# A change to a kernel

A Trainium2 kernel in raw Bass. Each change is traced through the code before it is run; then its result is given, and at the end why.

## The inputs

From the reference program:

~~~python
D_MODEL = 1024
BATCH = 1
SEQ = 1024
DEPTH = 1
HEAD_DIM = 64
SWA_Q_HEADS = 8
SWA_KV_HEADS = 2
SWA_GROUP = SWA_Q_HEADS // SWA_KV_HEADS
WINDOW = 128
FOX_HEADS = 4
MLA_HEADS = 4
MLA_Q_RANK = 256
MLA_KV_RANK = 128
MLA_NOPE_DIM = 64
MLA_ROPE_DIM = 32
MLA_V_DIM = 64
ROPE_THETA = 10000.0
REL_BUCKETS = 32
REL_MAX_DIST = 128
D_FF = 2816
CONV_WIDTH = 3
Q_BLOCK = 128
EPS = 1e-6
NEG_INF = -1e30
SWA_WIDTH = SWA_Q_HEADS * HEAD_DIM
FOX_WIDTH = FOX_HEADS * HEAD_DIM
MLA_WIDTH = MLA_HEADS * MLA_V_DIM
MIX_WIDTH = SWA_WIDTH + FOX_WIDTH + MLA_WIDTH
SWA_COLS = (SWA_Q_HEADS + 2 * SWA_KV_HEADS) * HEAD_DIM
FOX_COLS = 3 * FOX_HEADS * HEAD_DIM + FOX_HEADS
MLA_COLS = MLA_Q_RANK + MLA_KV_RANK + MLA_ROPE_DIM
IN_COLS = SWA_COLS + FOX_COLS + MLA_COLS
MLA_QK_DIM = MLA_NOPE_DIM + MLA_ROPE_DIM
GRID_W = 64
CTX_LEN = 256
N_HEADS = 8
N_KV_HEADS = 2
GQA_GROUP = N_HEADS // N_KV_HEADS
ATT_WIDTH = N_HEADS * HEAD_DIM
KV_WIDTH = N_KV_HEADS * HEAD_DIM
CONV_GROUPS = 8
def setup_inputs(seed=0):
    out = dict(first_inputs(seed))
    for name, value in second_inputs(seed + 1).items():
        if name != "x":
            out[name + "_2"] = value
    return out
def setup_inputs(seed=0):
    import zlib
    import numpy as np
    out = dict(_drawn_inputs(seed))
    spreads = {}
    factors = {'swa_sinks': 7.949,
     'conv_b': 3.275,
     'ctx_2': 6.707,
     'c_ctx_2': 3.308,
     'b_ada_2': 7.706,
     'sink_2': 8.0,
     'g_ffn_2': 5.123}
    for name, (base, spread) in spreads.items():
        noise = np.random.default_rng([zlib.crc32(name.encode()), seed]).standard_normal(out[name].shape)
        drawn = base * np.exp(spread * noise) if base else spread * noise
        out[name] = __import__('jax').numpy.asarray(drawn.astype(out[name].dtype))
    for name, factor in factors.items():
        out[name] = (out[name] * factor).astype(out[name].dtype)
    return out
~~~

## The kernel

This version passes the check below. Parts that the changes do not touch are left out, as marked.

~~~python
import math
from contextlib import ExitStack
import numpy as np
import concourse.bass as bass
from concourse import mybir
F32 = mybir.dt.float32
F32R = mybir.dt.float32r
BF16 = mybir.dt.bfloat16
U32 = mybir.dt.uint32
ALU = mybir.AluOpType
ACT = mybir.ActivationFunctionType
AX_X = mybir.AxisListType.X
P = 128
S = 1024
D = 1024
KT = D // P
NT = S // P
HALF = 512
# ... lines 19 to 25 left out
FT = FF // P
CTX = 256
NE = 16
CAP = 2 * S // NE
PARTS = 3 * KT
RING = 4
ROW = D + NE
ADA = 3 * D // 2
ITEM = 2048
COLS = {}
# ... lines 36 to 48 left out
def bass_two_blocks(nc, T):
    with ExitStack() as ctx:
        def sem(name):
            return ctx.enter_context(nc.semaphore(name))
        def split_views(*parts):
            out, at = [], 0
            with ExitStack() as early:
                for name, kb, shape in parts:
                    if kb * 256 > at:
                        early.enter_context(nc.sbuf_tensor(f"before_{name}", [P, kb * 256 - at], F32))
# ... lines 59 to 73 left out
        cols = ctx.enter_context(nc.sbuf_tensor("cols", [P, NCOLS], F32))
        const = ctx.enter_context(nc.sbuf_tensor("const", [P, NCONST], F32))
        tiny = ctx.enter_context(nc.sbuf_tensor("tiny", [P, 480], F32))
        maskbf = ctx.enter_context(nc.sbuf_tensor("maskbf", [P, 3, P], BF16))
        ps = ctx.enter_context(nc.psum_tensor("ps", [P, 8, 512], F32))
        def view(kb, n):
            at = int(kb * 256)
            a = int(kb >= 96)
            return arena[a][:, at - a * 96 * 256:at - a * 96 * 256 + n]
        def view3(kb, a, b):
            return view(kb, a * b).rearrange("p (a b) -> p a b", a=a)
        def col(name, j=0, n=1):
            return cols[:, COLS[name][0] + j:COLS[name][0] + j + n]
        def con(name):
            return const[:, CONST[name][0]:CONST[name][0] + CONST[name][1]]
        def bank(b, n=512):
            return ps[:, b, 0:n]
        def banks(b, n):
            return ps[:, b:b + (n + 511) // 512, :].rearrange("p a b -> p (a b)")[:, 0:n]
        slot = [view(8 * s, ITEM) for s in range(12)]
# ... lines 94 to 96 left out
        xT = view3(96, KT, S)
# ... lines 98 to 153 left out
        tok = [view(34, ROW), view(38.5, ROW)]
# ... lines 155 to 159 left out
        hT = view3(144, KT, S)
        posbf = view(140, 512)[0:NE].bitcast(BF16)
        wr = view(32, KT * NE).rearrange("p (k e) -> p k e", k=KT)
        cntj = view(192, S)
        xs = [view(96, ROW), view(100.5, ROW)]
        sgate = view(114, S)
        actx = view(118, S)
# ... lines 167 to 173 stand in the diff
        mod = tiny[:, 128:208].rearrange("p (a b) -> p a b", b=2)
        scT = tiny[:, 208:224].rearrange("p (k b) -> p k b", b=2)
        gsc = tiny[:, 224:248].rearrange("p (a b) -> p a b", b=8)
        sinkB = tiny[:, 248:264].rearrange("p (a b) -> p a b", b=8)
        epst = tiny[:, 264:265]
        nmax = tiny[:, 266:270]
        den = tiny[:, 270:274]
        rec = tiny[:, 278:282]
        vpad = tiny[:, 282:286]
# ... lines 183 to 189 stand in the diff
        idxu = tiny[:, 376:392].bitcast(U32)
        idxs = [tiny[:, 392 + b:393 + b].bitcast(U32) for b in range(2)]
        odxs = [tiny[:, 440 + b:441 + b].bitcast(U32) for b in range(2)]
        gslot = [tiny[:, 396 + b:397 + b] for b in range(2)]
        fss = tiny[:, 400:408]
        apad = tiny[:, 442:454]
        sden = tiny[:, 456:460]
# ... lines 197 to 214 left out
        wl = [sem(f"slot{s}_loaded") for s in range(12)]
        s_ehi = sem("expert_weight_high_ready")
        s_elo = sem("expert_weight_low_ready")
# ... lines 218 to 229 left out
        s_rte = sem("row_tile_evacuated")
        s_rt = sem("root_done")
        s_dg = sem("inverse_root_on_diagonal")
        s_bc = sem("inverse_root_broadcast")
        s_rs = sem("inverse_root_ready")
        s_h = sem("normalised")
        s_hb = sem("shifted")
        s_zn = sem("branch_scaled")
        s_x = sem("residual_added")
# ... lines 239 to 307 left out
        s_aff = sem("affinity_done")
        s_tkst = [sem("rows_stored0"), sem("rows_stored1")]
        s_at = sem("affinity_transposed")
# ... lines 311 to 316 stand in the diff
        s_g2e = sem("gate2_ready")
        s_gat = [sem("gathered0"), sem("gathered1")]
        s_yf = sem("expert_output_free")
# ... lines 320 to 342 left out
        class Chain:
            def __init__(self, eng, s):
                self.eng, self.s, self.base, self.k = eng, s, 0, 0
            def mark(self, ins):
                ins.then_inc(self.s, 1)
                self.k += 1
            def need(self):
                self.eng.wait_ge(self.s, self.base + self.k)
            def link(self, ins):
                self.mark(ins)
                self.need()
            def enter(self, it, per):
                self.static, self.per = self.base + self.k, per
                self.base, self.k = it * per + self.static, 0
            def leave(self, n):
# ... lines 358 to 364 stand in the diff
        T_V, T_IN, T_UQ, T_UKV, T_LV, T_MT, T_OUT, T_DN = 0, 4, 17, 21, 25, 29, 37, 45
        T_IA, T_IB, T_V2, T_CV, T_AT, T_OUT2 = 53, 56, 59, 60, 72, 76
        IN2 = (0, 1, 2, 0, 1, 2, 3, 4, 5, 6, 7, 8)
        G_OUT, G_UP, G_DN, G_IN2, G_OUT2 = 0, (8, 41), (30, 63), 74, 86
        W_UP, W_DN = (0, 2 * FT + FT - 1), (2 * FT, 4 * FT + FT - 1)
        def in2_used(i):
            return tps, 2 * T_IA + i + 1 if i < 12 else 2 * (T_CV + i - 12) + 2
        def parts_used(ph, half, g, q):
# ... lines 373 to 378 stand in the diff
            return PARTS * e + (KT + i)
        def expert_items(e, last):
            turn = [(1, e), (2, e)] if last else [(1, e), (0, e + 1), (2, e)]
            return [(j * KT + k, 4 * n + k // 2, k % 2, ee) for j, (n, ee) in enumerate(turn) for k in range(KT)]
        @block.sync
        def _(sp):
            sp.dma_start(cols[:], T["cols"]).then_inc(par, 16)
            sp.dma_start(const[:], T["const"]).then_inc(par, 16)
            sp.dma_start(fbias[0:4], T["forget_bias"].rearrange("a (h o) -> (a h) o", o=1)).then_inc(par, 16)
            sp.dma_start(sinkB[:, 0, :], T["swa_sinks"].to_broadcast([P, 8])).then_inc(par, 16)
            sp.dma_start(sinkB[:, 1, :], T["sink_2"].to_broadcast([P, 8])).then_inc(par, 16)
            sp.dma_start(relb, T["rel_bias"]).then_inc(par, 16)
            sp.dma_start(onehot, T["onehot"]).then_inc(par, 16)
            sp.dma_start(extm, T["extmask"]).then_inc(par, 16)
            for i in range(4):
                sp.dma_start(xT[:, 2 * i:2 * i + 2, :], T["xT"][:, 2 * i:2 * i + 2, :]).then_inc(xl[i], 16)
# ... lines 395 to 397 left out
            sp.dma_start(wv, T["w_in_v"]).then_inc(extra, 16)
            for i in range(7):
                if i == 2:
# ... lines 401 to 407 left out
                    sp.dma_start(mflip, bass.AP(ext_d, 0, [[1, P], [384, 8], [1, 256]])).then_inc(s_bias, 16)
                    sp.dma_start(rope1[64:96], T["rope1"]).then_inc(s_rope, 16)
# ... lines 410 to 412 left out
                sp.dma_start(slot[i % 2][:, 0:n], T["w_in"][:, i * ITEM:i * ITEM + n]).then_inc(wl[i % 2], 16)
            sp.dma_start(wuq, T["w_uq"]).then_inc(s_lat, 16)
            sp.dma_start(wukv, T["w_ukv"]).then_inc(s_lat, 16)
# ... lines 416 to 420 left out
            def stream(g0, n, src):
                if g0 < 2:
                    for g in range(2):
                        sp.dma_start(slot[g], src[:, g, :]).then_inc(s_wl[g], 16)
# ... lines 425 to 427 left out
                with sp.Fori(0, n // 2) as m:
                    for c in range(2):
                        sp.wait_ge(s_wlo, 4 * m + 2 * (g0 + c) - 2)
                        sp.dma_start(slot[(g0 + c) % 2], two[:, m, c, :]).then_inc(s_wl[(g0 + c) % 2], 16)
                if n % 2:
                    sp.wait_ge(s_wlo, 2 * (g0 + n - 1) - 2)
                    sp.dma_start(slot[(g0 + n - 1) % 2], src[:, n - 1, :]).then_inc(s_wl[(g0 + n - 1) % 2], 16)
            out1 = T["w_out"].rearrange("p (g n) -> p g n", n=ITEM)
            for g in range(KT):
                if g >= 2:
                    sp.wait_ge(s_wlo, 2 * (G_OUT + g) - 2)
                sp.dma_start(slot[g % 2], out1[:, g % (KT // 2), :]).then_inc(s_wl[g % 2], 16)
                if g == 1:
                    sp.wait_ge(s_S, U_ATT2)
                    sp.dma_start(xT, T["xT"]).then_inc(xld, 16)
            up0 = T["w_up"].rearrange("p (g n) -> p g n", n=ITEM)
            for g in range(2):
                sp.wait_ge(s_wlo, 2 * (G_UP[0] + g) - 2)
                sp.dma_start(slot[g], up0[:, g, :]).then_inc(s_wl[g], 16)
            for half in range(2):
# ... lines 448 to 452 left out
                for g in range(FT // 2):
                    sp.wait_ge(s_wlo, 2 * (G_DN[half] + g) - 2)
                    sp.dma_start(slot[(G_DN[half] + g) % 2], down[:, g, :]).then_inc(s_wl[(G_DN[half] + g) % 2], 16)
                    if half:
                        if g == 3:
                            sp.wait_ge(s_act, 2 * FT + 1)
                            sp.dma_start(ctxT, T["ctxT"]).then_inc(s_cl, 16)
# ... lines 460 to 468 left out
            for g, src in enumerate(IN2):
# ... lines 470 to 472 left out
                sp.dma_start(slot[g % 2], in2[:, src, :]).then_inc(s_wl[g % 2], 16)
                if g == 0:
                    sp.wait_ge(s_alo, 2 * FT)
                    sp.dma_start(rope2, T["rope2"]).then_inc(s_rp, 16)
            out2 = T["w_out2"].rearrange("p (g n) -> p g n", n=ITEM)
            def store_row(j):
                h, t = row_tile(j)
                sp.wait_ge(s_rte, j + 1)
                dst, n = (h_d, ROW) if h else (acc_d, D)
                sp.dma_start(dst[t * P:(t + 1) * P, :], tok[j % 2][:, 0:n]).then_inc(s_tkst[j % 2], 16)
            for g in range(KT):
                sp.wait_ge(s_wlo, 2 * (G_OUT2 + g) - 2)
                sp.dma_start(slot[(G_OUT2 + g) % 2], out2[:, g % (KT // 2), :]).then_inc(s_wl[(G_OUT2 + g) % 2], 16)
                if g == 1:
                    sp.wait_ge(tps, 2 * T_OUT2)
                    sp.dma_start(wr, T["w_router_2"][0].rearrange("(k p) e -> p k e", p=P)).then_inc(s_late, 16)
                if g == KT - 2:
                    store_row(0)
# ... lines 491 to 515 stand in the diff
                expert_weights(0, e + 2, expert_item(e, KT))
                expert_weights(2, e + 1, expert_item(e, 2 * KT))
            for n in (1, 2):
                expert_weights(n, NE - 1, expert_item(NE - 2, (n - 1) * 2 * KT))
            sp.wait_ge(s_elo, expert_item(NE - 2, 2 * KT))
# ... lines 521 to 524 left out
            for i in range(NT):
                sp.wait_ge(s_fo, i + 1)
                sp.dma_start(T["out"][0, i * P:(i + 1) * P, :], fin[i]).then_inc(s_out, 16)
# ... lines 528 to 530 left out
        def _(pe):
# ... lines 532 to 534 left out
            def mean(i):
                pe.wait_ge(s_ssq, i + 1)
                for t in range(NORM_N[i] // P):
                    m = pe.matmul(ps[:, NORM_PS[i], t:t + 1], NORM_AT[i][1][:, t * P:(t + 1) * P], con("mean")[:, 0:1], start=True, stop=True)
                m.then_inc(s_stat, 1)
            def spread(i):
                pe.wait_ge(s_dg, i + 1)
                for t in range(NORM_N[i] // P):
                    m = pe.matmul(ps[:, NORM_PS[i] + t // 4, (t % 4) * P:(t % 4 + 1) * P], con("mean"), NORM_AT[i][0][0][:, t * P:(t + 1) * P], start=True, stop=True)
                m.then_inc(s_bc, 1)
# ... lines 545 to 562 left out
            def loaded(ph, s, j):
                pe.wait_ge(wl[s], j * 16 + 16 * (loads_before(ph, s) + 1))
# ... lines 565 to 730 left out
            def output_part(i, between={}):
                t, h, half = T_OUT + i // 2, i % 2, i // KT
                pe.wait_ge(s_wlo, 2 * G_OUT + i + 1)
                tile_free(t, h)
                for k in range(KT):
                    if k in between:
                        between[k]()
                    ks = slice(k * HALF, (k + 1) * HALF)
                    m = passes(ps[:, 2 * (t % 2) + h, :], h, k, m_hi[:, half, ks], m_lo[:, half, ks], k == 0, k == KT - 1)
                m.then_inc(tps, 1)
            for i in range(KT):
                output_part(i)
            output_part(KT, {5: lambda: mean(3)})
# ... lines 744 to 751 stand in the diff
                    pe.wait_ge(s_wlo, 2 * g + (2 * G_UP[half] + q + 1))
                    if q == 0:
                        pe.wait_ge(s_uv, g + (half * FT + 1))
                    for k in range(KT):
                        if q == 0 and isinstance(g, int) and g == 0:
# ... lines 757 to 897 left out
            def output_part2(i, between={}):
# ... lines 899 to 905 left out
                    hi, lo = (o_hi, o_lo) if k < 4 else (c_hi, c_lo)
                    m = passes(ps[:, 2 * (t % 2) + h, :], h, k, hi[:, k % 4, hs], lo[:, k % 4, hs], k == 0, k == KT - 1)
# ... lines 908 to 920 stand in the diff
                    m = pe.matmul(ps[0:NE, 7, :], wr[:, k, :], hT[:, k, half * HALF:(half + 1) * HALF], start=(k == 0), stop=(k == KT - 1))
                m.then_inc(s_lgT, 1)
# ... lines 923 to 930 left out
            output_part2(KT, {4: lambda: mean(12)})
            output_part2(KT + 1, {2: lambda: spread(12)})
            for i in range(2):
                output_part2(KT + 2 + i, {1: lambda: row_turn(2 * i), 5: lambda: row_turn(2 * i + 1)})
            output_part2(KT + 4, {0: lambda: logits(0), 6: lambda: logit_rows(0)})
# ... lines 936 to 947 stand in the diff
            row_turn(11)
            pe.wait_ge(s_aff, 2)
# ... lines 950 to 952 left out
            pe.wait_ge(s_rte, 8)
# ... lines 954 to 957 left out
                row_turn(j)
            pe.wait_ge(s_sb, 1)
# ... lines 960 to 979 stand in the diff
                pe.wait_ge(s_elo, n + 1)
                for c in range(2):
                    w, out = slice(c * 512, (c + 1) * 512), ps[:, bank + c, :]
# ... lines 983 to 986 left out
            def turn_rows(e, b):
                pe.wait_ge(s_gat[b], 8 * e + (16 - 8 * b))
# ... lines 989 to 994 left out
            def expert(e, b, last=False):
# ... lines 996 to 1022 left out
        def _(act_e):
            ac = Chain(act_e, ach)
            sqn = [0, 0]
            def squares(i, src, ready, between={}):
                sqs, sm, _ = NORM_AT[i]
                n = NORM_N[i]
                for k in range(NORM_K[i]):
                    if k in between:
                        between[k]()
                    for w in (ready(k) or ()):
                        act_e.wait_ge(*w)
                    if k >= 3:
                        act_e.wait_ge(s_add, sqn[1] + k - 2)
                    act_e.activation(sm[:, 0:n] if k == 0 else sqs[k % 2][:, 0:n], src(k), ACT.Square).then_inc(s_sq, 1)
                sqn[1] += NORM_K[i] - 1
# ... lines 1038 to 1041 left out
            def spread(i):
                act_e.wait_ge(s_bc, i + 1)
                act_e.activation(NORM_AT[i][2][:, 0:NORM_N[i]], banks(NORM_PS[i], NORM_N[i]), ACT.Copy).then_inc(s_rs, 1)
# ... lines 1045 to 1119 left out
            def exps(n, g, cols_of, src, probs=probs, layer=None):
                for u in range(n):
# ... lines 1122 to 1132 left out
                    act_e.activation(probs[u % 2][:, 0:w], src(u), ACT.Exp, bias=nmax[:, c:c + 1], accum_out=den[:, c:c + 1]).then_inc(s_exp, 1)
# ... lines 1134 to 1140 left out
            for j in range(2):
                c, w = groups[j]
                with act_e.Fori(0, CH // 2) as m:
                    exps(8, m * 8 + (U_DENSE + 32 * j), lambda u: (u + 1) * P, lambda u: banks(2 * (u % 2), (u + 1) * P))
                    act_e.wait_ge(s_o, U_DENSE + 32 * j)
                    for i in range(2):
                        act_e.activation(gsq[i][:, 0:w], mixed[:, bass.ds(2 * m + i, 1), c:c + w].rearrange("p a c -> p (a c)"), ACT.Square,
                                         accum_out=gss[:, bass.ds(2 * m + i, 1), j:j + 1].rearrange("p a c -> p (a c)"))
# ... lines 1149 to 1152 left out
            def weight_high(gg, c, q, free):
                act_e.wait_ge(s_wl[c], 8 * gg + (16 - 8 * c))
                act_e.wait_ge(*free)
                act_e.activation(w_hi[:, q, :], slot[c][:, q * D:(q + 1) * D], ACT.Copy).then_inc(s_whi, 1)
            def gated_high(half, k, q, free):
                act_e.wait_ge(s_act, k + (half * FT + 2))
                act_e.wait_ge(*free)
                act_e.activation(a_hi[:, q, :], act[:, k, :], ACT.Copy).then_inc(s_ahi, 1)
# ... lines 1161 to 1163 left out
            for j, (c, w) in enumerate(groups):
                act_e.activation(grs[:, :, j:j + 1], gss[:, :, j:j + 1], ACT.Sqrt, bias=epst, scale=1.0 / w).then_inc(s_gq, 1)
            act_e.wait_ge(s_gr, 1)
            for i in range(NT):
                act_e.activation(mixed[:, i, 0:512], mixed[:, i, 0:512], ACT.Copy, scale=grs[:, i, 0:1]).then_inc(s_gna, 1)
            for k in range(KT):
                g = T_MT + k
                act_e.wait_ge(tps, 2 * g + 2)
                act_e.activation(m_hi[:, :, k * HALF:(k + 1) * HALF], banks(2 * (g % 4), S).rearrange("p (a b) -> p a b", a=2), ACT.Copy, scale=col("group", k)).then_inc(eva, 1)
# ... lines 1173 to 1175 left out
            def even_or_odd_part(i):
                act_e.wait_ge(tps, 2 * T_OUT + i + 1)
                act_e.activation(zT[i // KT][:, i % KT, :], ps[:, b1(T_OUT + i // 2) - 1 + i % 2, :], ACT.Copy).then_inc(eva if i % 2 else evv, 1)
            def next_part(i):
                if i >= KT or i % 2:
                    even_or_odd_part(i)
                if i != KT - 1:
                    output_high(i + 2)
            squares(3, lambda k: zT[0][:, k, :], lambda k: [(eva if k % 2 else evv, T_OUT + k // 2 + 1)], {k: (lambda k=k: next_part(k)) for k in range(KT)})
            output_high(KT + 1)
# ... lines 1186 to 1193 stand in the diff
            part_at = {1: lambda: next_part(KT + 5), 5: lambda: next_part(KT + 6)}
            for k in range(KT):
                act_e.wait_ge(s_fn, k + 1)
                act_e.activation(h_hi[:, k, :], sq[k % 2][:, 0:HALF], ACT.Copy).then_inc(s_hhi, 1)
# ... lines 1198 to 1202 left out
            for half in range(2):
                p0 = half * FT
                sl = G_UP[half] % 2
                def conv(j, bs=(0, 1)):
                    for b in bs:
# ... lines 1208 to 1211 left out
                        for q in range(2):
                            t = 2 * j + (q * FT + b)
                            act_e.activation(convy[b][q], ps[:, 2 * b + q, :], ACT.Identity, bias=cols[:, bass.ds(t + COLS["conv_b"][0], 1)],
                                             scale=cols[:, bass.ds(t + (COLS["conv_w"][0] + 2 * 2 * FT), 1)]).then_inc(s_ua, 1)
# ... lines 1216 to 1240 left out
                def first_half_high(k):
                    act_e.wait_ge(s_h, 27 + k + 1)
                    act_e.activation(h_hi[:, k, :], sq[k % 2][:, 0:HALF], ACT.Identity, bias=mod[:, k, 0:1]).then_inc(s_hb, 1)
# ... lines 1244 to 1296 left out
            act_e.activation(vc[:, :, :], ps[:, 5, 0:2 * P].rearrange("p (a b) -> p a b", a=2), ACT.Copy).then_inc(s_cxe, 1)
# ... lines 1298 to 1302 left out
            for t in range(12):
                input_high(t + 14)
                act_e.wait_ge(evv, T_CV + t + 1)
                act_e.activation(apad[:, t:t + 1], epst, ACT.Copy).then_inc(eva, 1)
# ... lines 1307 to 1312 left out
            for k in range(4):
                g = T_AT + k
                act_e.wait_ge(tps, 2 * g + 2)
                act_e.activation(o_hi[:, k, :], banks(2 * (g % 4), S), ACT.Copy).then_inc(eva, 1)
# ... lines 1317 to 1322 left out
            def logits_copied(half):
                act_e.wait_ge(s_lgT, half + 1)
                act_e.activation(lgT[:, half * HALF:(half + 1) * HALF], ps[0:NE, 7, :], ACT.Copy).then_inc(s_lgc, 1)
            def router_exp(half):
                act_e.wait_ge(s_rm, half + 1)
                act_e.activation(aff[:, 4 * half:4 * half + 4, :], aff[:, 4 * half:4 * half + 4, :], ACT.Exp).then_inc(s_re, 1)
            def row_out(j):
                h, t = row_tile(j)
                act_e.wait_ge(s_rtp, j + 1)
                if j >= 2:
                    act_e.wait_ge(s_tkst[j % 2], 16 * (j // 2))
# ... lines 1334 to 1340 stand in the diff
            output2_high(KT + 2)
            spread(12)
            shift_half(0, range(4))
            output2_high(KT + 3)
            shift_half(0, range(4, KT))
            squares(13, lambda k: xT[:, k, hi], lambda k: gated(KT + k),
                    {1: lambda: (row_out(0), row_out(1), output2_high(KT + 4)), 2: lambda: (row_out(2), row_out(3), output2_high(KT + 5)),
                     3: lambda: (logits_copied(0), router_exp(0), output2_high(KT + 6)), 4: lambda: (row_out(4), output2_high(KT + 7)),
                     5: lambda: (row_out(5), row_out(6)), 6: lambda: row_out(7)})
            root(13)
            row_out(8)
# ... lines 1352 to 1361 stand in the diff
                act_e.activation(x_hi[:, b].rearrange("p a b -> p (a b)"), banks(4, D), ACT.Copy).then_inc(s_xhi, 1)
            def silu(e, used):
                act_e.wait_ge(s_eu, used)
                if not isinstance(e, int) or e:
                    act_e.wait_ge(s_ga, e)
                act_e.activation(sgate, banks(0, D), ACT.Silu).then_inc(s_sg, 1)
            def part_high(n, sl, a, e, first=False):
                act_e.wait_ge(wl[sl], e * 16 + 16 * (loads_before("expert", sl) + 1))
                if not first:
                    act_e.wait_ge(s_eu, n + (1 - RING))
                act_e.activation(e_hi[:, (2 * sl + a) % RING, :], slot[sl][:, a * D:(a + 1) * D], ACT.Copy).then_inc(s_ehi, 1)
            def expert(e, b, last=False):
                for i, sl, a, ee in expert_items(e, last):
                    if isinstance(e, int) and e == 0 and i == RING - 1:
# ... lines 1376 to 1378 left out
                    if not last and i == 2 * KT + RING - 1:
                        silu(e + 1, expert_item(e, 2 * KT))
                    if i == (KT + 4 if last else 2 * KT):
# ... lines 1382 to 1392 stand in the diff
                    expert(2 * q + (1 + b), 1 - b)
            expert(NE - 1, 1, last=True)
            for i in range(NT):
                act_e.wait_ge(s_fl[i], 16)
                ac.mark(act_e.activation(fsq, fin[i], ACT.Square, accum_out=fss[:, i:i + 1]))
                ac.need()
                act_e.activation(frs[:, i:i + 1], fss[:, i:i + 1], ACT.Sqrt, bias=epst, scale=1.0 / D).then_inc(s_frt, 1)
            act_e.wait_ge(s_lr, 1)
            ac.link(act_e.activation(fsq, last_rows, ACT.Square, accum_out=last_ss))
            act_e.activation(last_rs, last_ss, ACT.Sqrt, bias=epst, scale=1.0 / D).then_inc(s_frt, 1)
        @block.vector
        def _(v):
            vc_ = Chain(v, vch)
            done = [0, 0]
            def sums(i, between={}):
                sqs, sm, rs = NORM_AT[i]
                n = NORM_N[i]
                for k in range(1, NORM_K[i]):
# ... lines 1411 to 1415 left out
                    v.tensor_tensor(sm[:, 0:n], sm[:, 0:n], sqs[k % 2][:, 0:n], ALU.add).then_inc(s_add, 1)
# ... lines 1417 to 1421 left out
                v.tensor_copy(vpad[:, 1:2], epst).then_inc(s_ssq, 1)
# ... lines 1423 to 1428 left out
            def spread_ready(i):
                v.wait_ge(s_rs, i + 1)
# ... lines 1431 to 1441 left out
            v.tensor_copy(vpad[:, 3:4], epst).then_inc(s_bf, 1)
            v.wait_ge(s_bl, 1)
            v.tensor_tensor(exts, ps[0:8, 4, 0:384], extm, ALU.add).then_inc(s_bls, 1)
# ... lines 1445 to 1637 left out
            for half in range(2):
                p0 = half * FT
                def taps(j, bs=(0, 1)):
                    for b in bs:
# ... lines 1642 to 1652 left out
                        for q in range(2):
# ... lines 1654 to 1660 left out
                            last = v.scalar_tensor_tensor(convy[b][q][:, 2:HALF], ps[:, 2 * b + q, 0:HALF - 2], cols[:, bass.ds(t + w0, 1)],
# ... lines 1662 to 1749 left out
            for t in range(12):
# ... lines 1751 to 1768 left out
                else:
                    vc_.link(v.tensor_tensor(convm[:, c, :], both, convo, ALU.mult))
                    v.tensor_copy(vpad[:, 0:1], epst).then_inc(evv, 1)
                    v.tensor_copy(vpad[:, 1:2], epst).then_inc(s_cv, 1)
# ... lines 1773 to 1784 left out
            for k in range(4):
                g = T_AT + k
                v.wait_ge(eva, g + 1)
                v.tensor_tensor(o_lo[:, k, :], banks(2 * (g % 4), S), o_hi[:, k, :].bitcast(F32), ALU.subtract).then_inc(evv, 1)
            def gated(i):
                hs, m = slice(i // KT * HALF, (i // KT + 1) * HALF), i % KT
                v.wait_ge(tps, 2 * T_OUT2 + i + 1)
                v.scalar_tensor_tensor(xT[:, m, hs], ps[:, b0(T_OUT2 + i // 2) + i % 2, :], mod[:, m + 16, 0:1], xT[:, m, hs],
                                       ALU.mult, ALU.add).then_inc(eva if i % 2 else evv, 1)
            def scaled(half, rs, ks):
                hs = slice(half * HALF, (half + 1) * HALF)
                for k in ks:
                    v.scalar_tensor_tensor(hT[:, k, hs], xT[:, k, hs], gsc[:, 2, k:k + 1], rs, ALU.mult, ALU.mult).then_inc(s_h, 1)
            def affinity(half):
                part = slice(4 * half, 4 * half + 4)
                lg = ps[:, 6, 0:4 * NE].rearrange("p (a b) -> p a b", a=4)
                v.wait_ge(s_lg, half + 1)
                vc_.link(v.tensor_reduce(rmx[:, part], lg, AX_X, ALU.max))
                v.tensor_tensor(aff[:, part, :], lg, rmx[:, part].unsqueeze(2).to_broadcast([P, 4, NE]), ALU.subtract).then_inc(s_rm, 1)
                v.wait_ge(s_re, half + 1)
                vc_.link(v.tensor_reduce(rsum[:, part], aff[:, part, :], AX_X, ALU.add))
                vc_.link(v.reciprocal(rsum[:, part], rsum[:, part]))
                vc_.link(v.tensor_tensor(aff[:, part, :], aff[:, part, :], rsum[:, part].unsqueeze(2).to_broadcast([P, 4, NE]), ALU.mult))
                spaced = aff32.rearrange("p (r c e) -> p c r e", r=2, c=4)[:, 2 * half:2 * half + 2, :, 0:NE]
                v.tensor_copy(spaced, aff[:, part, :].rearrange("p (c r) e -> p c r e", r=2)).then_inc(s_aff, 1)
# ... lines 1810 to 1818 left out
            def second_gated(k):
                gated(KT + k)
                if k == 3:
                    affinity(0)
# ... lines 1823 to 1832 stand in the diff
                eight = ranked[:, 8 * r:8 * r + 8]
                vc_.link(v.max(eight, chunk))
                if r < CAP // 8 - 1:
# ... lines 1836 to 1847 left out
            vc_.link(v.tensor_reduce(thr[0:32], merged[0][0:32], AX_X, ALU.min))
            v.wait_ge(s_at, 2)
            wide = banks(4, S)[0:NE]
            vc_.mark(v.tensor_scalar(picks[0:NE], wide, thr[0:NE], None, ALU.is_gt, ALU.add, accum_out=above[0:NE]))
            vc_.link(v.tensor_scalar(picks[32:32 + NE], wide, thr[0:NE], None, ALU.is_equal))
            vc_.mark(v.tensor_scalar(room[0:NE], above[0:NE], -1.0, float(CAP), ALU.mult, ALU.add))
# ... lines 1854 to 1870 stand in the diff
                v.tensor_tensor(x_lo[:, b].rearrange("p a b -> p (a b)"), banks(4, D), x_hi[:, b].rearrange("p a b -> p (a b)").bitcast(F32), ALU.subtract).then_inc(s_xe, 1)
            def part_low(n, sl, a):
                r = (2 * sl + a) % RING
                v.wait_ge(s_ehi, n + 1)
                v.tensor_tensor(e_lo[:, r, :], slot[sl][:, a * D:(a + 1) * D], e_hi[:, r, :].bitcast(F32), ALU.subtract).then_inc(s_elo, 1)
            def output(e, b, used):
                v.wait_ge(s_eu, used)
                v.wait_ge(s_gs, e + 1)
                v.wait_ge(s_yf, e + 1)
                v.scalar_tensor_tensor(yx[b], banks(6, D), gslot[b], gt2B, ALU.mult, ALU.mult).then_inc(s_ys, 1)
            def expert(e, b, last=False):
                v.wait_ge(s_gat[b], 8 * e + (16 - 8 * b))
                v.tensor_copy(gslot[b], xs[b][:, bass.ds(e + D, 1)]).then_inc(s_gs, 1)
                for i, sl, a, _ in expert_items(e, last):
# ... lines 1885 to 1888 left out
                    if i == KT + RING - 1:
                        v.wait_ge(s_sg, e + 1)
                        v.wait_ge(s_eu, expert_item(e, KT))
                        v.tensor_tensor(actx, banks(2, D), sgate, ALU.mult).then_inc(s_ga, 1)
                    if i == (KT + 4 if last else 2 * KT):
# ... lines 1894 to 1901 stand in the diff
                for b in range(2):
                    expert(2 * q + (1 + b), 1 - b)
            expert(NE - 1, 1, last=True)
# ... lines 1905 to 1910 left out
            v.wait_ge(s_gat[0], 16 * (NE // 2 + 1))
            v.tensor_tensor(last_rows, last_rows, yx[1], ALU.add).then_inc(s_lr, 1)
# ... lines 1913 to 1916 left out
        def _(gp):
            gc = Chain(gp, gch)
            def first_low(n):
                w = KT * (P if n < 12 else QK)
                gp.wait_ge(s_ihi, 1 + n + 1)
                gp.tensor_tensor(w_lo[:, n % 2, 0:w], slot[n // 2 % 2][:, n % 2 * D:n % 2 * D + w], w_hi[:, n % 2, 0:w].bitcast(F32), ALU.subtract).then_inc(s_ilo, 1)
# ... lines 1923 to 2125 left out
        "w_in": np.concatenate([_tiles(w[:, order]), _tiles(w[:, last], QK)], 1),
# ... lines 2127 to 2134 left out
def kernel(**inputs):
# ... lines 2136 to 2138 left out
    arrays, T = {}, {}
    for name, x in {**_layout(inputs), **_constants()}.items():
        x = np.ascontiguousarray(x)
        arrays["in_" + name] = x
        T[name] = nc.dram_tensor("in_" + name, x.shape, mybir.dt.from_np(x.dtype), kind="ExternalInput").ap()
    T["out"] = nc.dram_tensor("out_rows", (1, S, D), F32, kind="ExternalOutput").ap()
# ... lines 2145 to 2147 left out
~~~

## The check

Each version is built for the chip and then run in the instruction-level simulator with its race detector on. The run must end, and the outputs must be finite and agree with the reference within bounds. A version can fail by a data race, a semaphore race, a deadlock, NaN or inf, wrong values, a read of memory that it has not written, or a refusal by the build. The simulator fills memory that was never written with NaN and refuses most reads of bytes that still belong to an earlier tile.

## Change 1, to the kernel above

~~~diff
--- before.py
+++ after.py
@@ -167,7 +167,8 @@
         yx = [view(148, S), view(152, S)]
         gt2B = view(156, D)
         g_fin = view(160, D)
-        silu_b = view3(64, KT, P)
+        silu_b = view3(48, KT, P)
+        cnta = view(196, S)
         fin = [view(4 * i, D) for i in range(8)]
         last_rows = xs[0][:, 0:D]
         fsq = view(164, D)
@@ -183,7 +184,7 @@
         gss = tiny[:, 286:310].rearrange("p (a b) -> p a b", b=3)
         grs = tiny[:, 310:334].rearrange("p (a b) -> p a b", b=3)
         fbias = tiny[:, 334:335]
-        thr, above, room = tiny[:, 336:337], tiny[:, 337:338], tiny[:, 338:339]
+        thr, above, room, edge = tiny[:, 336:337], tiny[:, 337:338], tiny[:, 338:339], tiny[:, 339:340]
         rsum = tiny[:, 344:352]
         rmx = tiny[:, 352:360]
         idxf = tiny[:, 360:376]
@@ -311,6 +312,7 @@
         s_pos = sem("positions_done")
         s_pb = sem("positions_broadcast")
         s_cnt = sem("positions_counted")
+        s_cna = sem("positions_counted_act")
         s_idx = sem("indices_done")
         s_sb = sem("silu_columns_ready")
         s_g2 = sem("gate2_computed")
@@ -358,7 +360,7 @@
                 assert self.k == self.per, (self.k, self.per)
                 self.base, self.k = self.static + n * self.per, 0
         PH = ["w_in", "gate2", "expert"]
-        USE = {"w_in": [4, 3, 0, 0], "gate2": [1, 1, 1, 1], "expert": [NE] * 12}
+        USE = {"w_in": [4, 3, 0, 0], "gate2": [0] * 8 + [1] * 4, "expert": [NE] * 12}
         def loads_before(ph, s):
             return sum(USE[p][s] if s < len(USE[p]) else 0 for p in PH[:PH.index(ph)])
         U_SWA, U_DENSE, U_ATT2, U_END = 0, 64, 128, 192
@@ -373,6 +375,8 @@
             if ph == "down" and isinstance(g, int) and g == FT // 2 - 1 and q == 1:
                 return tps, 2 * (T_DN + 4 * half) + 8
             return s_wu, 2 * g + ((W_UP if ph == "up" else W_DN)[half] + q + 1)
+        def row_bank(j):
+            return (4 if j < 8 else 0) + 2 * (j % 2)
         def row_tile(j):
             return (j // 4) % 2, 4 * (j // 8) + j % 4
         def expert_item(e, i):
@@ -491,25 +495,31 @@
             for j in range(1, 8):
                 store_row(j)
             wga = T["w_ada_2"].rearrange("l (k a p) n -> l k p a n", a=2, p=P)[0]
+            wx = [T[n].rearrange("l e (j a p) n -> (l e) j p a n", a=2, p=P) for n in ("w_gate_2", "w_up_2", "w_down_2")]
+            def expert_weights(n, e, used=None, js=range(4)):
+                for j in js:
+                    if used is not None:
+                        sp.wait_ge(s_elo, used + (2 * j + 2))
+                    src = wx[n][e, j] if isinstance(e, int) else wx[n][bass.ds(e, 1), j].rearrange("o p a n -> p (o a) n")
+                    sp.dma_start(slot[4 * n + j].rearrange("p (a n) -> p a n", a=2), src).then_inc(wl[4 * n + j], 16)
             sp.wait_ge(tps, 2 * (T_OUT2 + 8))
+            expert_weights(0, 0)
+            for j in range(8, 10):
+                store_row(j)
+            sp.wait_ge(s_hb, 5 * KT)
             for i in range(4):
-                sp.dma_start(slot[i].rearrange("p (a n) -> p a n", a=2), wga[i][:, :, 5 * D:6 * D]).then_inc(wl[i], 16)
-            for j in range(8, 2 * NT):
+                sp.dma_start(slot[8 + i].rearrange("p (a n) -> p a n", a=2), wga[i][:, :, 5 * D:6 * D]).then_inc(wl[8 + i], 16)
+            for j in range(10, 2 * NT):
                 store_row(j)
             sp.dma_start(gt2B, T["b_ada_2"][:, 5 * D:6 * D].to_broadcast([P, D])).then_inc(s_late, 16)
             sp.dma_start(g_fin, T["g_final_2"].rearrange("(a d) -> a d", a=1).to_broadcast([P, D])).then_inc(s_late, 16)
             for b in range(2):
                 sp.wait_ge(s_tkst[b], 16 * NT)
-            wx = [T[n].rearrange("l e (j a p) n -> (l e) j p a n", a=2, p=P) for n in ("w_gate_2", "w_up_2", "w_down_2")]
+            expert_weights(1, 0, None, range(2))
             sp.wait_ge(s_g2, 1)
-            def expert_weights(n, e, used=None):
-                for j in range(4):
-                    if used is not None:
-                        sp.wait_ge(s_elo, used + (2 * j + 2))
-                    src = wx[n][e, j] if isinstance(e, int) else wx[n][bass.ds(e, 1), j].rearrange("o p a n -> p (o a) n")
-                    sp.dma_start(slot[4 * n + j].rearrange("p (a n) -> p a n", a=2), src).then_inc(wl[4 * n + j], 16)
-            for n in range(3):
-                expert_weights(n, 0)
+            expert_weights(1, 0, None, range(2, 4))
+            sp.wait_ge(s_gat[0], 16)
+            expert_weights(2, 0)
             expert_weights(0, 1, 0)
             with sp.Fori(0, NE - 2) as e:
                 expert_weights(1, e + 1, expert_item(e, 0))
@@ -744,8 +754,9 @@
             output_part(KT + 1, {1: lambda: spread(3)})
             for i in range(2, 5):
                 output_part(KT + i)
-            output_part(KT + 5, {2: lambda: mean(4), 7: lambda: spread(4)})
-            for i in range(6, KT):
+            output_part(KT + 5, {5: lambda: mean(4)})
+            output_part(KT + 6, {1: lambda: spread(4)})
+            for i in range(7, KT):
                 output_part(KT + i)
             def up(half, g, b):
                 for q in range(2):
@@ -908,13 +919,16 @@
                 m.then_inc(tps, 1)
             def row_turn(j):
                 h, t = row_tile(j)
-                src, bank = (hT if h else xT), (4 if j < 8 else 2 * (j % 2))
-                if j < 8 or j >= 10:
-                    pe.wait_ge(s_rte, j if j <= 8 else j - 1)
+                src, bank = (hT if h else xT), row_bank(j)
+                if 2 <= j < 8 or j >= 10:
+                    pe.wait_ge(s_rte, j - 1)
+                if j == 5:
+                    pe.wait_ge(s_aff, 1)
                 for k in range(KT):
                     m = pe.transpose(ps[:, bank + k // 4, (k % 4) * P:(k % 4 + 1) * P], src[:, k, t * P:(t + 1) * P], ident)
                 m.then_inc(s_rtp, 1)
             def logits(half):
+                pe.wait_ge(s_rte, 4 + 4 * half)
                 pe.wait_ge(s_late, 16)
                 for k in range(KT):
                     pe.wait_ge(s_hb, (3 + half) * KT + k + 1)
@@ -936,12 +950,12 @@
             output_part2(KT + 5, {5: lambda: row_turn(4)})
             output_part2(KT + 6, {1: lambda: row_turn(5), 5: lambda: row_turn(6)})
             output_part2(KT + 7, {1: lambda: row_turn(7)})
-            mean(13)
             pe.wait_ge(evv, T_OUT2 + 8)
             pe.wait_ge(eva, T_OUT2 + 8)
             row_turn(8)
+            mean(13)
+            spread(13)
             row_turn(9)
-            spread(13)
             logits(1)
             row_turn(10)
             logit_rows(1)
@@ -960,20 +974,21 @@
             pe.wait_ge(s_rte, 2 * NT)
             for k in range(KT):
                 if k % 2 == 0:
-                    loaded("gate2", k // 2, 0)
+                    loaded("gate2", 8 + k // 2, 0)
                 for c in range(2):
-                    m = pe.matmul(ps[:, 2 + c, :], silu_b[:, k, :], slot[k // 2][:, (k % 2) * D + c * 512:(k % 2) * D + (c + 1) * 512],
+                    m = pe.matmul(ps[:, 2 + c, :], silu_b[:, k, :], slot[8 + k // 2][:, (k % 2) * D + c * 512:(k % 2) * D + (c + 1) * 512],
                                   start=(k == 0), stop=(k == KT - 1))
             m.then_inc(s_g2, 1)
             pe.wait_ge(s_pos, 1)
             for e in range(NE):
-                if e >= 2:
-                    pe.wait_ge(s_cnt, e - 1)
+                if e >= 3:
+                    pe.wait_ge(s_cna if e % 2 == 0 else s_cnt, (e - 3) // 2 + 1)
                 for c in range(2):
-                    b = 4 + 2 * (e % 2) + c
+                    b = (4, 6, 0)[e % 3] + c
                     m = pe.matmul(ps[:, b, :], identb[0:NE, e:e + 1].to_broadcast([NE, P]), posbf[:, c * 512:(c + 1) * 512], start=True, stop=True)
                 m.then_inc(s_pb, 1)
-            pe.wait_ge(s_cnt, NE)
+            pe.wait_ge(s_cnt, NE // 2)
+            pe.wait_ge(s_cna, NE // 2)
             pe.wait_ge(s_g2e, 1)
             def item(n, k, hi, lo, bank):
                 r = k % RING
@@ -1186,8 +1201,7 @@
             root(3)
             next_part(KT)
             spread(3)
-            squares(4, lambda k: xT[:, k, 0:HALF], lambda k: [(s_x, k + 1)], {1: lambda: next_part(KT + 1), 5: lambda: next_part(KT + 2)})
-            next_part(KT + 3)
+            squares(4, lambda k: xT[:, k, 0:HALF], lambda k: [(s_x, k + 1)], {1: lambda: next_part(KT + 1), 3: lambda: next_part(KT + 2), 6: lambda: next_part(KT + 3)})
             root(4)
             next_part(KT + 4)
             spread(4)
@@ -1334,7 +1348,7 @@
                 if h:
                     act_e.wait_ge(s_aff, j // 8 + 1)
                     act_e.activation(tok[j % 2][:, D:ROW], aff[:, t, :], ACT.Copy)
-                act_e.activation(tok[j % 2][:, 0:D], banks(4 if j < 8 else 2 * (j % 2), D), ACT.Copy).then_inc(s_rte, 1)
+                act_e.activation(tok[j % 2][:, 0:D], banks(row_bank(j), D), ACT.Copy).then_inc(s_rte, 1)
             squares(12, lambda k: xT[:, k, lo], gated, {k: (lambda k=k: output2_high(k + 1)) for k in range(1, KT)})
             output2_high(KT + 1)
             root(12)
@@ -1352,10 +1366,10 @@
             row_out(9)
             spread(13)
             shift_half(1, range(KT))
+            act_e.activation(apad[:, 0:1], epst, ACT.Exp)
             logits_copied(1)
-            row_out(10)
             router_exp(1)
-            for j in range(11, 2 * NT):
+            for j in range(10, 2 * NT):
                 row_out(j)
             def columns(e, b):
                 act_e.wait_ge(s_xt, e + 1)
@@ -1382,11 +1396,17 @@
                         act_e.wait_ge(s_at2, e + 1)
                         act_e.activation(t_hi.rearrange("p a b -> p (a b)"), banks(4, D), ACT.Copy).then_inc(s_thi, 1)
                     part_high(expert_item(e, i), sl, a, ee)
+            act_e.wait_ge(s_pos, 1)
+            for e in range(1, NE, 2):
+                act_e.wait_ge(s_pb, e + 1)
+                act_e.activation(cnta, banks((4, 6, 0)[e % 3], S), ACT.Sign, bias=edge, scale=-1.0, accum_out=idxf[:, e:e + 1]).then_inc(s_cna, 1)
+            for k in range(RING):
+                part_high(k, k // 2, k % 2, 0, True)
             for b in range(2):
                 act_e.wait_ge(s_tkst[b], 16 * NT)
             columns(0, 0)
-            for k in range(KT):
-                part_high(k, k // 2, k % 2, 0, k < RING)
+            for k in range(RING, KT):
+                part_high(k, k // 2, k % 2, 0)
             expert(0, 0)
             with act_e.Fori(0, NE // 2 - 1) as q:
                 for b in range(2):
@@ -1823,10 +1843,11 @@
             sums(13, {k: (lambda k=k: second_gated(k)) for k in range(2, KT)})
             scaled(1, inverse(13), range(KT))
             vc_.mark(v.memset(picks[0:48], 0.0))
-            affinity(1)
+            vc_.mark(v.tensor_scalar(edge, con("slot"), 0.5, None, ALU.add))
             for k in range(KT):
                 last = v.tensor_scalar(silu_b[:, k, :], con("mean"), scT[:, k, 0:1], float(D), ALU.mult, ALU.mult)
             last.then_inc(s_sb, 1)
+            affinity(1)
             v.wait_ge(s_at, 1)
             vc_.link(v.tensor_copy(chunk, ps[:, 7, 0:2 * P]))
             for r in range(CAP // 8):
@@ -1854,17 +1875,23 @@
             vc_.link(v.tensor_tensor_scan(counted[0:48], picks[0:48], picks[0:48], 0.0, ALU.add, ALU.max))
             vc_.link(v.tensor_copy(equals[0:NE], counted[32:32 + NE]))
             v.scalar_tensor_tensor(posbf, equals[0:NE], room[0:NE], counted[0:NE], ALU.min, ALU.add).then_inc(s_pos, 1)
+            def index(e):
+                if e % 2:
+                    v.wait_ge(s_cna, e // 2 + 1)
+                    v.tensor_scalar(idxu[:, e:e + 1], idxf[:, e:e + 1], 0.5, S / 2.0, ALU.mult, ALU.add).then_inc(s_idx, 1)
+                    return
+                v.wait_ge(s_pb, e + 1)
+                v.tensor_scalar(cntj, banks((4, 6, 0)[e % 3], S), con("slot"), None, ALU.is_le, ALU.add, accum_out=idxf[:, e:e + 1]).then_inc(s_cnt, 1)
+                v.wait_ge(s_cnt, e // 2 + 1)
+                v.tensor_copy(idxu[:, e:e + 1], idxf[:, e:e + 1]).then_inc(s_idx, 1)
             for e in range(NE):
-                if e == 2:
+                if e:
+                    v.wait_ge(s_cnt, (e + 1) // 2)
+                index(e)
+                if e == 5:
                     v.wait_ge(s_g2, 1)
                     v.wait_ge(s_late, 48)
                     v.tensor_tensor(gt2B, banks(2, D), gt2B, ALU.add).then_inc(s_g2e, 1)
-                if e:
-                    v.wait_ge(s_cnt, e)
-                v.wait_ge(s_pb, e + 1)
-                v.tensor_scalar(cntj, banks(4 + 2 * (e % 2), S), con("slot"), None, ALU.is_le, ALU.add, accum_out=idxf[:, e:e + 1]).then_inc(s_cnt, 1)
-                v.wait_ge(s_cnt, e + 1)
-                v.tensor_copy(idxu[:, e:e + 1], idxf[:, e:e + 1]).then_inc(s_idx, 1)
             v.memset(vpad[:, 0:1], 0.0).then_inc(s_ys, 1)
             def columns_low(e, b):
                 v.wait_ge(s_xhi, e + 1)
@@ -1894,8 +1921,10 @@
                         v.wait_ge(s_thi, e + 1)
                         v.tensor_tensor(t_lo.rearrange("p a b -> p (a b)"), banks(4, D), t_hi.rearrange("p a b -> p (a b)").bitcast(F32), ALU.subtract).then_inc(s_ae, 1)
                     part_low(expert_item(e, i), sl, a)
+            for k in range(RING):
+                part_low(k, k // 2, k % 2)
             columns_low(0, 0)
-            for k in range(KT):
+            for k in range(RING, KT):
                 part_low(k, k // 2, k % 2)
             expert(0, 0)
             with v.Fori(0, NE // 2 - 1) as q:
~~~

### Trace

**Step 1. The hunks, in order.**
- `silu_b` moves from 64 KiB to 48 KiB; `cnta` is new at 196 KiB.
- `edge` is `tiny[:, 339:340]`; `s_cna` is a new semaphore.
- `USE["gate2"]` moves from slots 0–3 to slots 8–11.
- `row_bank` sends rows j<8 to banks 4–5 or 6–7, and later rows to banks 0–1 or 2–3.
- SP loads expert 0's gate weights early, gate2 into slots 8–11, up weights in two halves, and down weights after `s_gat[0]`.
- PE moves `mean(4)`, `spread(4)`, `mean(13)` and `spread(13)`, and changes the row and logit waits.
- Position broadcasts rotate over three bank pairs and two counters.
- ACT moves `next_part`, `row_out(10)` and the first four `part_high`, and adds an `Exp` and the `Sign` counts.
- DVE moves `silu_b` before `affinity(1)`, and adds `edge`, `index` and the early `part_low`.

**Step 2. Slots.** A slot is 8 KiB. `silu_b` takes 48–52 KiB, inside slot 6. Could slot 6 be loaded while PE reads `silu_b`? Slots 4 and 5 load first; slots 6 and 7 come after `sp.wait_ge(s_g2, 1)`, and `s_g2` rides on the last gate2 matmul. `tok` and `wr` (32–42.6 KiB) lie in slots 4–5, which wait for `s_tkst[b]` at 128. Row 10's transpose follows `logits(1)` on PE, so `wr` has been read by then.

**Step 3. Load counts.** `w_in` gives slot 0 four loads and slot 1 three. Expert 0 then waits for 80 on `wl[0]`, 64 on `wl[1]`, and 16 on `wl[2]` and `wl[3]`. Gate2 waits for 16 on `wl[8]`; the down weights wait for 32. The second load of slot 8 is issued after SP's `s_g2` wait, so it cannot overwrite gate2 or overlap the first count.

**Step 4. SP order.** Rows 8 and 9 are stored before `s_hb >= 40`. ACT reaches `shift_half(1)` after `row_out(9)`, which needs only row 7's store (`s_tkst[1] >= 64`). Row 10 needs row 8's store, already issued. `s_gat[0] >= 16` needs indices and stored rows, neither of which needs down weights, on the lines shown.

**Step 5. Rows below 8.** Row 0 takes 4–5, row 1 takes 6–7, row 2 waits for `s_rte >= 1`, row 3 for 2. `logits(0)` writes bank 7 after `s_rte >= 4`, so row 3 is out. Row 5 returns to 6–7 after `s_rte >= 4` and `s_aff >= 1`; the affinity has then read bank 6, and bank 7 was copied earlier. Row 7 waits for 6, that is, for row 5.

**Step 6. Can these waits cycle?** ACT does rows 0–1 at square 1, rows 2–3 at square 2, and the logits copy at square 3. PE's `logits(0)` therefore needs only earlier ACT work. `affinity(0)` needs `logit_rows(0)` in part KT+4; row 5 sits in KT+6. No cycle shows.

**Step 7. Row 1 against norm 12.** Row 1 has lost its wait: the old `s_rte >= 1` implied ACT's `spread(12)` had read its bank. ACT issues `output2_high(KT + 2)` before `spread(12)`, so that high part does not imply the read. If `NORM_PS[12]` is 6 or 7, row 1 could overwrite a bank ACT still reads. `NORM_PS`, the waits in lines 899–905 and the engine making the low parts are left out. Row 0 already wrote 4–5 at this point without an effective wait. This remains open.

**Step 8. Norm 13.** `mean(13)` waits for `s_ssq` 14; that needs ACT's square 7, which follows `row_out(7)` in ACT's FIFO. Banks 4–7 are evacuated by then. Row 8 precedes it but waits only for the output parts. ACT's `root(13)` needs `mean(13)`, which does not need `row_out(8)`. `logits(1)` waits for `s_rte >= 8`.

**Step 9. Norm 4.** ACT runs `next_part(KT+1..KT+3)` at squares 1, 3 and 6. `next_part(KT+3)` makes the high part for KT+5, whose k=5 holds `mean(4)`. `root(4)` follows, `next_part(KT+4)` feeds KT+6, and its k=1 holds `spread(4)`. The order is consistent; the low parts' engine is left out.

**Step 10. Count broadcasts.** e=0,1,2 use 4–5, 6–7, 0–1. e=3 reuses 4–5 after `s_cnt >= 1` (e=0); e=4 reuses 6–7 after `s_cna >= 1` (e=1); e=15 waits for `s_cnt >= 7` (e=12). Since e and e−3 differ in parity, the chosen counter is right. Banks 2–3 keep gate2 until DVE adds it after e=5. `s_rte >= 16` freed 0–1 and `s_pos` freed 4–7. At the end PE waits for both counters at 8.

**Step 11. Values.** Sign of `slot + 0.5 - pos` on integers is +1 for pos ≤ slot and −1 otherwise. The sum is 2c−1024, and `0.5, S / 2.0` returns c exactly. For e=1 DVE waits for `s_cna >= 1`; for e=15, 8. Even and odd `idxf` columns have separate writers.

**Step 12. `edge`.** It is marked on the DVE chain, and the later links wait for the whole count. ACT reads it after `s_pos`, so it is written and ordered. ACT may read PSUM with an SBUF bias.

**Step 13. Early expert parts.** ACT makes items 0–3 with `first=True`, then columns, then items 4–7 with `s_eu >= 1..4`. DVE follows the same order, and PE's first items need only items 0–3 and the columns. No mutual wait. The places of `e_hi` and `e_lo` are left out, so their overlap with scratch such as `cntj`, which e=14 may still write, cannot be tested.

**Step 14. Small moves.** `row_out(10)` after `router_exp(1)`: PE's row 11 waits for `s_rte >= 10`, which is row 9, so nothing cycles. The `Exp` into `apad[:, 0:1]` has a written input. The arena's upper end is left out, so the 200 KiB reach of `cnta` cannot be added up.

**Step 15. Weighing.** No printed line establishes a fault. The riskiest access is row 1 into banks 6–7, dependent on an unseen bank number; after that come the unseen neighbours of `silu_b` and `e_hi`. Among the visible changes, the three-way bank rotation is closed by `pe.wait_ge(s_cna if e % 2 == 0 else s_cnt, (e - 3) // 2 + 1)`. The forecast is a pass, with a PSUM race as the main alternative.

Verdict before the run: it passes the check (chance of passing: 62 in 100).

### Result

The version failed with a data race.

~~~text
PsumBankConflict: PSUM bank conflict (core 0): PE WRITE(ps) and the earlier Activation READ(ps) both use PSUM bank 6, partitions 0-31, and nothing orders them: the earlier instruction is Activation instruction #980 and engine PE is only synchronized with Activation instructions through #979.
Prior Instruction I-10351 : ACT Activation wait:S[inverse_root_broadcast]>=13 out=[dt.float32@arena0_set+19456:[[24576, 128], [1, 512]]] in=[dt.float32@ps_set+3072:[[4096, 128], [1, 512]], 0, 1, 0] func=ActivationFunctionType.Copy  update:S[inverse_root_ready]++1
Current Instruction I-7116 :  PE Matmult out=[dt.float32@ps_set+3072:[[4096, 128], [1, 128]]] in=[dt.float32@const_set:[[865, 128], [1, 128]], dt.float32@arena1_set+128:[[26624, 128], [1, 128]]] start_tensor_calc=True stop_tensor_calc=True is_transpose=True tile_size=(128, 128) tile_position=(0, 0) 
~~~

## Trying a fix

Step 7 found this. The message's Activation #980 is `spread(12)`, waiting for `inverse_root_broadcast` 13 and reading bank 6; PE I-7116 is row 1's transpose. PE must wait for that read's own increment, `s_rs` 13, before row 1; `s_rte` 1 would also wait for row 0.

~~~diff
--- before.py
+++ after.py
@@ -921,4 +921,6 @@
                 h, t = row_tile(j)
                 src, bank = (hT if h else xT), row_bank(j)
+                if j == 1:
+                    pe.wait_ge(s_rs, 13)
                 if 2 <= j < 8 or j >= 10:
                     pe.wait_ge(s_rte, j - 1)
~~~

ACT's read raises `s_rs` from 12 to 13, so row 1 cannot reach bank 6 before it. PE issues `spread(12)` one output part earlier, and ACT's `spread(12)` precedes both row copies, so no cycle appears. Row 0 stays in banks 4 and 5. The remaining risk is a hidden second fault: the repeated ACT writes to `cnta`, its place at 196 KiB, or the unseen places of `e_hi` and `e_lo`. These weigh less than the closed race. Chance of passing: 85 in 100.

The patched version failed with a data race.

~~~text
RaceCondition: Single-core race (core 0)
WRITE(arena1) without proper synchronization with prior op WRITE(arena1) which is Activation instruction #1041, but this WRITE is only synchronized with Activation instructions through #1040.
Prior Instruction I-10498 : ACT Activation wait:S[positions_broadcast]>=2 out=[dt.float32@arena1_set+25600:[[26624, 128], [1, 1024]], dt.float32@tiny_set+361:[[480, 128], [1, 1]]] in=[dt.float32@ps_set+3072:[[4096, 128], [1, 1024]], dt.float32@tiny_set+339:[[480, 128], [1, 1]], -1, 0] func=ActivationFunctionType.Sign  update:S[positions_counted_act]++1
[cut]
~~~

### A second try, on top of the first

The bank 6 conflict is gone; its cause stood, and it had hidden this race. The message, cut at the end, names two writes of `arena1`. The earlier, Activation #1041, waits for `positions_broadcast` 2, so it is the `Sign` of e=1, writing 1024 values at word 25600, which is `cnta` at 196 KiB. The later is likely e=3's `Sign`, the next write of `cnta`: it waits only for `s_pb` 4, and PE reaches that broadcast through `s_cnt` 1, which says nothing of e=1's `Sign`. The line the change added, writing every odd count to one `cnta`, sets it off. A repair must wait for the previous count: before e, (e - 1) / 2 increments of `s_cna`, or `e // 2`. DVE's `cntj` already has such a wait, `s_cnt`.

~~~diff
--- before.py
+++ after.py
@@ -1402,4 +1402,5 @@
             for e in range(1, NE, 2):
                 act_e.wait_ge(s_pb, e + 1)
+                act_e.wait_ge(s_cna, e // 2)
                 act_e.activation(cnta, banks((4, 6, 0)[e % 3], S), ACT.Sign, bias=edge, scale=-1.0, accum_out=idxf[:, e:e + 1]).then_inc(s_cna, 1)
             for k in range(RING):
~~~

For e=1 the wait is for 0; for e=3 it is for 1, up to 7 for e=15. Each counts only `Sign` instructions that ACT issued earlier, so it cannot deadlock, and each write of `cnta` follows the last. No value or count changes. What remains is a fault behind this one: the early `part_high` and `part_low` may share bytes with `cnta`, `cntj` or other scratch, since the places of `e_hi` and `e_lo` are left out. Chance of passing: 80 in 100.

The patched version passed the check.

Both races are gone. Each wait orders its pair. The first was run without the second, in the first try; the second was not run without the first, and the patched version was not run on a chip. The second gives up starting a `Sign` before the previous one completes. "A repair must wait for the previous count" is too strong: alternating two buffers, with a wait for the count two back, also orders every pair. The places of `e_hi` and `e_lo` raised no fault.

## Why change 1 failed

Before the change row 1 used banks 4–5 and waited for `s_rte >= 1`; row 0's evacuation follows `spread(12)` in ACT's FIFO.

The deciding rule: two engines on one PSUM bank and partition quadrant must be ordered. The Trainium skill's PSUM page says a TensorE write meeting a ScalarE read there raises `PSUM_COLLISION`, and the read mostly returns wrong data. A chip would be harmed whenever the two overlap (not run).

The second rule is the check's: a ScalarE write to bytes an earlier write covers must be ordered after it, on the same engine too. No printed line reads `cnta`, so no printed value rests on its order. As far as the printed lines show, the second wait satisfies the check and changes no result; the first removes the fault that a chip could meet.

The trace in hindsight. Step 7 named the exact pair and lost wait, then stopped at "If `NORM_PS[12]` is 6 or 7" and "This remains open"; step 15 turned that into "No printed line establishes a fault". That sentence is false: the second race, between the `Sign` writes to `cnta`, can be read from printed lines alone. The bank could be narrowed from print. `mean(12)` and `spread(12)` run inside output parts that occupy banks 0–3, which leaves 4–7. In the passing kernel row 0 writes 4–5 with only `s_rte >= 0`, in the same part KT+2. Since that kernel passed the race check, 4–5 were very likely not norm 12's bank. Row 1 covers both 6 and 7, so either remaining value collides. Step 7 noted row 0's missing wait but did not draw this inference.

Step 5 stated "row 1 takes 6–7" and checked only other rows, the logits and the affinity as users of those banks, not norm 12. Step 14 treated `cnta` for space alone; successive `Sign` activations rewrite it, and the printed wait between them, `act_e.wait_ge(s_pb, e + 1)`, does not cover the previous `Sign`. The first try's run showed that this place fails by itself once row 1 is ordered; the patched version adds `act_e.wait_ge(s_cna, e // 2)`.

To carry over. When a change moves a PSUM tile to another bank pair and relaxes its wait, list every engine's last access to the new banks and find the wait that orders each. Where a bank number is not printed, use the passing version's unguarded writes to exclude candidates. For a scratch output that ACT or DVE rewrites in a loop, find the wait or the explicit drain that covers its previous write, even on one engine.
